# A change to a kernel

A Trainium2 kernel in raw Bass. Each change is traced through the code before it is run; then its result is given, and at the end why.

## The inputs

From the reference program:

~~~python
D_MODEL = 1024
BATCH = 1
SEQ = 1024
DEPTH = 1
MIX_WIDTH = D_MODEL
ATTN_WIDTH = MIX_WIDTH // 2
POOL_WIDTH = MIX_WIDTH - ATTN_WIDTH
HEAD_DIM = 64
N_HEADS = ATTN_WIDTH // HEAD_DIM
POOL_WINDOWS = (2, 4, 8, 16)
N_POOL_GROUPS = len(POOL_WINDOWS)
POOL_GROUP = POOL_WIDTH // N_POOL_GROUPS
D_FF = 4 * D_MODEL
PLE_DIM = 256
Q_BLOCK = 128
LN_EPS = 1e-5
RMS_EPS = 1e-6
DN_ALPHA = float((2 * DEPTH) ** 0.25)
DN_BETA = float((8 * DEPTH) ** -0.25)
PROJ_WIDTH = 3 * ATTN_WIDTH + POOL_WIDTH
_first_inputs = first_inputs
_narrow_inputs = first_inputs
CHUNK = 64
MIX_WIDTH_2 = D_MODEL
CONV_CH = MIX_WIDTH_2 // 2
CONV_WIDTH = 31
CONV_GROUPS = 8
HGRN_WIDTH = MIX_WIDTH_2 - CONV_CH
HGRN_HEADS = 4
HGRN_DK = HGRN_WIDTH // HGRN_HEADS
HGRN_DV = HGRN_WIDTH // HGRN_HEADS
IN_COLS = 2 * CONV_CH + 4 * HGRN_WIDTH
D_FF_2 = 4 * D_MODEL
GN_EPS = 1e-5
_first_inputs_2 = second_inputs
_narrow_inputs_2 = second_inputs
N_MEM = 256
EPS = 1e-6
MLSTM_HEADS = 4
QKV_BLOCK = 4
def setup_inputs(seed=0):
    out = dict(first_inputs(seed))
    for name, value in second_inputs(seed + 1).items():
        if name != "x":
            out[name + "_2"] = value
    for name, value in third_inputs(seed + 2).items():
        if name != "x":
            out[name + "_3"] = value
    return out
def setup_inputs(seed=0):
    import zlib
    import numpy as np
    out = dict(_drawn_inputs(seed))
    spreads = {}
    factors = {'g_norm_3': 2.792, 'conv_b_3': 10.27, 'g_head_3': 5.899, 'g_mem_3': 2.978}
    for name, (base, spread) in spreads.items():
        noise = np.random.default_rng([zlib.crc32(name.encode()), seed]).standard_normal(out[name].shape)
        drawn = base * np.exp(spread * noise) if base else spread * noise
        out[name] = __import__('jax').numpy.asarray(drawn.astype(out[name].dtype))
    for name, factor in factors.items():
        out[name] = (out[name] * factor).astype(out[name].dtype)
    return out
~~~

## The kernel

This version passes the check below. Parts that the changes do not touch are left out, as marked.

~~~python
import numpy as np
import concourse.bass as bass
import concourse.mybir as mybir
F32 = mybir.dt.float32
F32R = mybir.dt.float32r
ALU = mybir.AluOpType
ACT = mybir.ActivationFunctionType
AX = mybir.AxisListType
P = 128
S = 1024
D = 1024
NT = S // P
NK = D // P
HALF = 512
COLS = 512
# ... lines 16 to 29 left out
        self.sem, self.n = sem, 0
# ... lines 31 to 34 left out
class Weights:
# ... lines 36 to 39 left out
        self.issued = 0
        self.used = 0
# ... lines 42 to 46 left out
    def load(self, eng, wbuf, ap):
        n = self.issued
        if n >= 2:
            eng.wait_ge(self.mm_done, self.ends[n - 2])
        k = ap.shape[1]
        dst = wbuf[:, n % 2, 0:k, 0:ap.shape[2]] if len(ap.shape) == 3 else wbuf[:, n % 2].rearrange("p (k h) n -> p k h n", h=2)
        eng.dma_start(dst, ap).then_inc(self.loaded[n % 2], 16)
        self.issued += 1
def chunk(w, c, rows=0):
    return w[rows:rows + D, c * COLS:(c + 1) * COLS].rearrange("(k p) n -> p k n", p=P)
def pe_chunk(pe, m, lhs, rhs, n_out, wait_before=None):
    wt = m.wt
# ... lines 59 to 61 left out
    for g in range(n_out):
        G = wt.outs
# ... lines 64 to 73 left out
def pe_feature_chunk(pe, m, xT, width=S, **kw):
# ... lines 75 to 78 left out
def pe_token_chunk(pe, m, xT, tiles=NT, **kw):
# ... lines 80 to 100 left out
def pe_split_chunk(pe, m, x, x_high, w_high, at, feature, first=False, wait_before=None, halves_first=False):
    wt = m.wt
    slot = m.wbuf[:, wt.used % 2]
    for g in range(8):
        pe.wait_ge(m.split_done, at - 1 if first and g == 0 else at)
        G = wt.outs
        pe.wait_ge(wt.bank_free, G + 1)
        if wait_before:
            wait_before(g)
        for k in range(NK):
            if feature:
                tile, half = (g % 4, g // 4) if halves_first else (g // 2, g % 2)
                w = [t[:, k, tile * P:(tile + 1) * P] for t in (w_high, slot)]
                v = [high_of(t, k, half * HALF, (half + 1) * HALF) for t in (x_high, x)]
                mm = split_products(m, pe, m.bank[:, G % NBANK, :], w, v, k == 0, k == NK - 1)
            else:
                low = x(k) if callable(x) else x[:, k, :]
                v = [high_of(x_high, k, g * P, (g + 1) * P), low[:, g * P:(g + 1) * P]]
                mm = split_products(m, pe, m.bank[:, G % NBANK, :], v, [t[:, k, :] for t in (w_high, slot)], k == 0, k == NK - 1)
        mm.then_inc(wt.mm_done, 1)
        wt.outs += 1
    wt.used += 1
# ... lines 123 to 128 left out
class Norm:
    def __init__(self, m, name, eps, gain, offset, hi):
        self.m, self.eps, self.gain, self.offset, self.hi = m, eps, gain, offset, hi
        self.var_ready, self.root_ready, self.rows_ready, self.turned, self.copied, self.high, self.x_low, self.w_low_done = (
            m.sem(f"{name}_{s}") for s in ("var_ready", "root_ready", "rows_ready", "turned", "copied", "high", "x_low", "w_low"))
# ... lines 134 to 173 left out
    def tensor(self, pe, i):
        m = self.m
        pe.wait_ge(self.rows_ready, i + 1)
        for g in range(2):
# ... lines 178 to 182 left out
            t.then_inc(self.turned, 1)
# ... lines 184 to 207 left out
    def scalar_copy(self, act, i):
        m = self.m
        for k in range(NK):
            if k % 4 == 0:
                act.wait_ge(self.turned, 2 * i + k // 4 + 1)
            ins = act.activation(m.xT[:, k, i * P:(i + 1) * P], m.bank[:, 6 + k // 4, (k % 4) * P:(k % 4 + 1) * P],
                                 ACT.Identity, scale=self.gain[:, k:k + 1], bias=self.offset[:, k:k + 1])
            if k % 4 == 3:
                ins.then_inc(self.copied, 1)
# ... lines 217 to 225 left out
def pool_steps(m, pool, u, g, w, buf_a, buf_b, diff_ready):
    src, bufs, d = u[:, g, :], [buf_a, buf_b], 1
    while d < w:
# ... lines 229 to 231 left out
        pool.tensor_tensor(dst[:, d:S], src[:, d:S], src[:, 0:S - d], ALU.add).then_inc(m.pool_link.sem, 1)
# ... lines 233 to 244 left out
def add_product(dve, m, i, n, base):
    x = m.X[:, i, n * COLS:(n + 1) * COLS]
    G = base + i
    dve.wait_ge(m.wt.mm_done, G + 1)
    return dve.tensor_tensor(x, x, m.bank[:, G % NBANK, :], ALU.add)
class Modulation:
    UNITS, FIRST, BUFS = 24, 14, 7
    N = 2 * P
# ... lines 253 to 285 stand in the diff
            dve.scalar_tensor_tensor(total, w[:, k, :], self.m.c_act[:, k:k + 1], total, op0=ALU.mult,
                                     op1=ALU.add).then_inc(self.step if k < NK - 1 else self.done, 1)
# ... lines 288 to 294 stand in the diff
        m = self.m
        dve.tensor_tensor(m.mod[:, c0:c1], m.bank[:, bank, c0:c1], m.cols("b_ada", c0, c1 - c0), ALU.add).then_inc(self.taken, 1)
# ... lines 297 to 329 stand in the diff
    wt.plan([8, 8])
    base = wt.outs
    F.early, norm.lead = norm, F
    F.place(wt.used + 2, base + 16)
    x_high, w_high = m.R[1], [quarter(m.R[4], 0), m.extra[:].rearrange("p (k n) -> p k n", n=COLS)]
    n0 = wt.used
    ready, x_upper = m.sem("mix_out_1_w_split"), m.sem("mix_out_1_x_upper")
    M = m.modulation
    with nc.Block() as block:
        @block.sync
        def _(sp):
            for n in range(3, 7):
                M.load(sp, n)
            sp.wait_ge(M.done, 3)
            wt.load(sp, m.wbuf, chunk(a.w_out, 1))
            for i in range(4, NT):
                sp.dma_start(m.X[:, i, :], a.x0_spill[i]).then_inc(x_upper, 16)
            for n in range(7, M.FIRST):
                M.load(sp, n)
            wt.load(sp, m.wbuf, following[0])
# ... lines 350 to 352 left out
            wt.load(sp, m.wbuf, following[1])
            F.lead_sync(sp)
        @block.tensor
        def _(pe):
            TURN_AFTER = {0: (0,), 1: (1, 2), 2: (3, 4), 3: (5,), 4: (6,), 6: (7, 8), 7: (9,), 8: (10, 11), 9: (12, 13)}
            def products(c, before=None):
                slot = m.wbuf[:, (n0 + c) % 2]
                for g in range(NT):
                    G = wt.outs
# ... lines 362 to 379 left out
        def _(dve):
# ... lines 381 to 384 left out
            def add(i, n):
                G = base + NT * n + i
# ... lines 387 to 415 left out
            for i in range(NT):
                if i == 4:
                    dve.wait_ge(M.turned, M.FIRST)
# ... lines 419 to 431 left out
class SevenProducts:
# ... lines 433 to 441 left out
    def __init__(self, m, name, a, regions, first, scaled=False):
        self.m, self.name, self.scaled = m, name, scaled
# ... lines 444 to 450 left out
        self.stored = sems("stored_even", "stored_odd")
# ... lines 452 to 454 left out
        self.evicted, self.u_added = sems("evicted", "u_added")
# ... lines 456 to 477 left out
        self.w_high = [R4[:, r:r + 2, :].rearrange("p a (b n) -> p (a b) n", n=2 * P) for r in at]
# ... lines 479 to 482 left out
        self.total = [piece(XH, 7, 0), piece(XH, 7, 1)] + ([spare[:, 0, :], spare[:, 1, :]] if scaled else gb)
# ... lines 484 to 493 left out
        self.n0, self.base = n0, base
# ... lines 495 to 518 left out
        half, tile = g // 4, g % 4
# ... lines 520 to 560 left out
        sem, need = self.chunk_in(1 + i // 2)
# ... lines 562 to 576 left out
    def w_low(self, dve, i, parts):
        m = self.m
        for n in parts:
# ... lines 580 to 584 left out
            ins = low_part(m, dve, self.s_high[i % 2][n - 1], self.s_low[i % 2][n - 1])
# ... lines 586 to 598 left out
        for squares, tile, half in ((1, 0, 0), (2, 1, 0), (3, 2, 0), (4, 3, 0), (6, 1, 1)):
# ... lines 600 to 649 left out
        return sum(self.slice_of(k)[1] in ("P5", "P7", "P6", "P4") for k in range(n + 1))
def seven_product_feed_forward(nc, m, F, w_up, w_down, following, tail, x_spill, gain_offset=None, ahead=None):
    wt, piece, block_of = m.wt, F.piece, F.block
    n0, base = F.n0, F.base
# ... lines 654 to 661 left out
    M = m.modulation
    def stage(i):
        return F.stage[i % 2]
    def stored_after(i):
        return 16 * sum(7 if k < 12 else 4 for k in range(i % 2, i + 1, 2))
    with nc.Block() as block:
        @block.sync
        def _(sp):
            def store(sem, dst, src):
                sp.dma_start(dst, src).then_inc(sem, 16)
            def load_chunk(c):
# ... lines 673 to 676 left out
                sp.dma_start(m.wbuf[:, F.chunk_slot(c)], chunk(w_up, c)).then_inc(F.chunk_in(c)[0], 16)
            def store_pair(i, of=("C22", "C11", "C12", "C21")):
                pc, sem = stage(i), F.stored[i % 2]
                spill = [F.left_spill[t, 2 + i] for t in range(7)] if i < 12 else None
                for c in of:
# ... lines 682 to 688 left out
                    if i < 12:
                        if c == "C21":
                            for n_sum, (t, p) in enumerate(((3, 4), (4, 5), (5, 3), (6, 6))):
                                sp.wait_ge(F.h_sum, 4 * i + n_sum + 1)
                                store(sem, spill[t], pc[p])
                        store(sem, spill[{"C11": 0, "C21": 1, "C22": 2}[c]], pc[at])
                    else:
                        tile, half = {"C11": (0, 0), "C12": (0, 1), "C21": (1, 0), "C22": (1, 1)}[c]
                        store(sem, F.end_spill[2 * (i - 12) + tile][:, half * HALF:(half + 1) * HALF], pc[at])
# ... lines 698 to 706 left out
            for q in range(2):
                h, pc = F.first_h, F.first_sum
                spill = [F.left_spill[t, q] for t in range(7)]
# ... lines 710 to 729 left out
            for s in range(2):
                sp.wait_ge(F.stored[s], stored_after(12 - s))
# ... lines 732 to 750 left out
            if F.scaled:
# ... lines 752 to 755 left out
            for n in range(8, F.SLICES):
                if F.scaled and 9 <= n < 13:
                    load_row(n - 5)
                if F.scaled and n == 13:
                    load_raw(2, 0)
                if F.scaled and 14 <= n < 18:
# ... lines 762 to 772 left out
                if n == 52:
# ... lines 774 to 785 stand in the diff
                    sp.dma_start(end_h_low, F.end_spill.rearrange("t p n -> p t n")).then_inc(F.end_h_in, 16)
                load_left(n)
            wt.issued += 8
            sp.wait_ge(F.ready, F.SLICES)
            for i in [] if F.scaled else range(NT):
# ... lines 791 to 799 stand in the diff
                sp.wait_ge(tail.x_ready, i + 1)
                sp.dma_start(x_spill[i], m.X[:, i, :]).then_inc(m.half_out[i // 4], 16)
            wt.load(sp, m.wbuf, following[1])
# ... lines 803 to 870 left out
        def _(dve):
# ... lines 872 to 988 left out
                    due.setdefault(min(F.SLICES - 1, last + (4 + g if last + 7 < F.WIDE else 2 + g // 2)), []).append((Q, g))
            for n in range(2, F.SLICES):
# ... lines 991 to 998 stand in the diff
                if 37 <= n < 41:
# ... lines 1000 to 1017 left out
            dve.wait_ge(F.u_added, 12)
# ... lines 1019 to 1030 left out
        def _(act):
# ... lines 1032 to 1037 left out
            def p1(i):
                if i >= 2:
                    act.wait_ge(F.stored[i % 2], stored_after(i - 2))
# ... lines 1041 to 1105 left out
class FirstGates:
    LEAD = 3
    ORDER = [(0, 0), (0, 1), (0, 2), (0, 3), (1, 0), (0, 4), (1, 1), (0, 5),
             (1, 2), (0, 6), (1, 3), (0, 7), (1, 4), (1, 5), (1, 6), (1, 7)]
    def __init__(self, m, n0, base):
        self.m, self.n0, self.base = m, n0, base
        self.x_high, self.w_high = m.R[3], [quarter(m.R[4], h) for h in range(2)]
# ... lines 1113 to 1116 left out
    def load(self, sp, a):
        sp.dma_start(self.p_rows, a.p[0, 0].rearrange("(i p) n -> p i n", p=P)).then_inc(self.p_in, 16)
        sp.dma_start(self.w_ple, a.w_ple[0].rearrange("(k p) n -> p k n", p=P)).then_inc(self.p_in, 16)
# ... lines 1120 to 1143 left out
def per_layer_embedding(nc, m, a, G, following, V):
    wt = m.wt
    tail = Tail(m, "ln3", "layer norm", m.mod[:, 8:16], m.mod[:, 0:8], at=0)
    tail.xh, tail.junk = ([m.extra[:, (2 * n + b) * D:(2 * n + b + 1) * D] for b in range(2)] for n in range(2))
    x_high, w_high, ORDER = G.x_high, G.w_high, G.ORDER
    AHEAD = 12
    wt.plan([AHEAD, 16 - AHEAD])
    base, n0, split0 = wt.outs, wt.used, m.splits
    assert base == G.base and n0 == G.n0
    V.early = tail
    V.place(n0 + 2, base + 16, w_high[0])
    tail.split_ahead(V, V.n0, lambda i: x_high[:, :, i * P:(i + 1) * P], w_high[0])
    turned, copied, ple_done, ple_free = (m.sem(f"ple_{x}") for x in ("turned", "copied", "done", "bank_free"))
    p_in, p_rows, w_ple = G.p_in, G.p_rows, G.w_ple
    gate_ready, gated = G.gate_ready, G.gated
    gb = m.R[2][:, 0:2, :]
# ... lines 1160 to 1166 stand in the diff
            def spill(i):
                sp.wait_ge(tail.x_ready, i + 1)
                sp.dma_start(a.x_spill[i], m.X[:, i, :]).then_inc(m.spilled, 16)
            sp.wait_ge(turned, 4)
            for at, v in ((0, a.ln3_g), (1, a.ln3_b)):
                sp.dma_start(gb[:, at, :], v.partition_broadcast(P)).then_inc(gb_in, 16)
            wt.load(sp, m.wbuf, following[0])
            for i in range(6):
                spill(i)
            wt.load(sp, m.wbuf, following[1])
            for i in range(6, NT):
                spill(i)
        @block.tensor
        def _(pe):
            def turn_p():
                pe.wait_ge(p_in, 32)
                for k in range(2):
                    for half in range(2):
# ... lines 1185 to 1190 left out
                        t.then_inc(turned, 1)
            def ple(q):
                c, g = ORDER[q]
                if q >= 2:
                    pe.wait_ge(ple_free, q - 1)
                for k in range(2):
# ... lines 1197 to 1212 stand in the diff
                    pe.wait_ge(copied, 4)
                    for n in range(4):
                        ple(n)
                    pe.wait_ge(m.split_done, split0 + 1)
                if q >= 4:
                    ple(q)
                if q in TURN_BEFORE:
                    tail.turn(pe, TURN_BEFORE[q])
                G.product(pe, q)
            wt.used += 2
            wt.outs += 16
            for n in range(4):
                tail.turn(pe, 4 + n)
                V.lead_tensor(pe, n)
        @block.vector
        def _(dve):
            def take(q):
                c, i = ORDER[q]
                x = m.X[:, i, c * COLS:(c + 1) * COLS]
                dve.wait_ge(gate_ready, q + 1)
                dve.wait_ge(ple_done, q + 1)
                dve.tensor_tensor(gate[q % 4], gate[q % 4], m.bank[:, 4 + q % 2, :], ALU.mult).then_inc(ple_free, 1)
                dve.wait_ge(ple_free, q + 1)
                m.dve_link(dve, dve.tensor_tensor(x, x, gate[q % 4], ALU.add))
                dve.sem_inc(gated, 1)
            residual = m.norm_2.residual
            residual(dve, 0)
            split_weights(dve, m, n0 + 1, w_high[1])
# ... lines 1241 to 1248 stand in the diff
            def norm(i):
                tail.norm(dve, i, gb[:, 0, :], gb[:, 1, :])
            for q in range(4, 13):
                c, i = ORDER[q]
                take(q)
# ... lines 1254 to 1261 left out
            take(13)
# ... lines 1263 to 1267 left out
            take(14)
# ... lines 1269 to 1280 left out
        def _(act):
            for n in range(4):
                act.wait_ge(turned, n + 1)
# ... lines 1284 to 1307 left out
class Tail:
    LAG = 3
    splits_x = False
    def __init__(self, m, name, kind, gain, offset, gate=None, at=1):
        self.m, self.kind, self.gain, self.offset, self.gate, self.name = m, kind, gain, offset, gate, name
        self.stat_ready, self.root_ready, self.x_ready, self.x_root, self.rows_ready, self.turned, self.copied = (
            m.sem(f"{name}_{s}") for s in ("stat_ready", "root_ready", "x_ready", "x_root", "rows_ready", "turned", "copied"))
# ... lines 1315 to 1319 left out
    def split_ahead(self, lead, n, hi, w_high):
        m = self.m
        self.splits_x, self.lead, self.w_n, self.hi, self.w_high = True, lead, n, hi, w_high
        self.x_high, self.x_low, self.w_high_done, self.w_low_done = (
            m.sem(f"{self.name}_{s}") for s in ("x_high", "x_low", "w_high", "w_low"))
# ... lines 1325 to 1328 left out
    def to_high(self, dve, i):
        dve.wait_ge(self.copied, 2 * i + 2)
        high_part(self.m, dve, self.hi(i), self.tile(i)).then_inc(self.x_high, 1)
# ... lines 1332 to 1389 left out
    def rows(self, dve, i):
# ... lines 1391 to 1393 left out
        if i >= 2:
            dve.wait_ge(self.turned, 2 * i - 2)
        m.dve_link(dve, dve.reciprocal(xr[:, 2:3], xr[:, 1:2]))
        dve.tensor_scalar(self.xh[i % 2], m.X[:, i, :], xr[:, 2:3], None, ALU.mult).then_inc(self.rows_ready, 1)
    def turn(self, pe, i):
        m = self.m
        pe.wait_ge(self.rows_ready, i + 1)
        for g in range(2):
            if i >= 1:
                pe.wait_ge(self.copied, 2 * i + g - 1)
            for k in range(4):
                t = pe.transpose(m.bank[:, 6 + g, k * P:(k + 1) * P],
                                 self.xh[i % 2][:, (4 * g + k) * P:(4 * g + k + 1) * P], m.ident)
            t.then_inc(self.turned, 1)
# ... lines 1408 to 1430 left out
    def scalar_copy(self, act, i):
        m = self.m
        for k in range(NK):
            if k % 4 == 0:
                act.wait_ge(self.turned, 2 * i + k // 4 + 1)
            ins = act.activation(m.xT[:, k, i * P:(i + 1) * P], m.bank[:, 6 + k // 4, (k % 4) * P:(k % 4 + 1) * P],
                                 ACT.Identity, scale=self.gain[:, k:k + 1],
                                 bias=self.offset[:, k:k + 1] if self.offset is not None else 0.0)
            if k % 4 == 3:
                ins.then_inc(self.copied, 1)
# ... lines 1441 to 1458 left out
class FirstProjection:
# ... lines 1460 to 1462 left out
        self.n0, self.base, self.w_high = n0, base, w_high
    def product(self, pe, n):
        m, half, tile = self.m, n // 4, n % 4
        pe.wait_ge(m.wt.bank_free, self.base + n + 1)
        for k in range(NK):
            w = [t[:, k, tile * P:(tile + 1) * P] for t in (self.w_high, m.wbuf[:, self.n0 % 2])]
            v = [t[:, k, half * HALF:(half + 1) * HALF] for t in (self.x_high, m.xT)]
# ... lines 1470 to 1476 left out
class FirstValues(FirstProjection):
    def take(self, act, n):
        m, o = self.m, n % 4
        act.wait_ge(m.wt.mm_done, self.base + n + 1)
        act.activation(self.val[:, o, (n // 4) * HALF:(n // 4 + 1) * HALF], m.bank[:, (self.base + n) % NBANK, :],
                       ACT.Identity, bias=m.c("b_in_2", o)).then_inc(m.wt.bank_free, 1)
    def lead_scalar(self, act, n):
        self.take(act, n)
def project_2(nc, m, a, V, following):
    wt = m.wt
    wt.plan([8] * 6)
    base = wt.outs
    val, gate = m.R[2][:, 0:4, :], m.R[2][:, 4:8, :]
    q, fl, iv, g = m.R[3][:, 0:4, :], m.R[3][:, 4:8, :], m.i2, m.R[4][:, 4:8, :]
    irow = m.gb[:, 0, 0:HALF]
    irow_in, gated, tap = m.sem("b_i_in"), m.sem("conv_input"), m.sem("conv_tap")
# ... lines 1493 to 1505 stand in the diff
                wt.load(sp, m.wbuf, ap)
        @block.tensor
        def _(pe):
            pe.wait_ge(V.early.x_low, NT)
            for g in range(LEAD, 8):
# ... lines 1511 to 1517 stand in the diff
            for n in range(TAKEN, 8):
                V.take(act, n)
# ... lines 1520 to 1526 stand in the diff
                    act.activation(iv[:, o, :], src, ACT.Copy).then_inc(wt.bank_free, 1)
# ... lines 1528 to 1541 left out
        def _(dve):
            def split(c):
                if c == 4:
                    dve.wait_ge(wt.mm_done, base + 16)
                if c == 5:
# ... lines 1547 to 1553 stand in the diff
                dve.wait_ge(gated, k + 1)
                dve.tensor_scalar(gate[:, k, :], val[:, k, :], m.c("w_dw", (CONV_W - 1) * 4 + k), m.c("b_dw", k),
# ... lines 1556 to 1561 stand in the diff
                    dve.wait_ge(tap, n - 3)
                    y = gate[:, k, lag:S]
                    dve.scalar_tensor_tensor(y, val[:, k, 0:S - lag], m.c("w_dw", (CONV_W - 1 - lag) * 4 + k), y,
                                             op0=ALU.mult, op1=ALU.add).then_inc(tap, 1)
                    n += 1
def group_norm_and_hgrn(nc, m, a):
    wt = m.wt
# ... lines 1569 to 1571 left out
    ex = m.extra[:].rearrange("p (b s) -> p b s", s=S)
# ... lines 1573 to 1607 left out
    with nc.Block() as block:
# ... lines 1609 to 1620 left out
        def _(pe):
# ... lines 1622 to 1665 left out
            def turn(h):
                pe.wait_ge(s.ks_ready, h * NL + NL)
                if h == 0:
                    pe.wait_ge(s.gn_root, 8)
                else:
                    pe.wait_ge(s.ors_ready, 2 * h)
                for half in range(2):
                    for c in range(4):
                        t0 = (4 * half + c) * P
                        mm = pe.transpose(m.bank[:, 6 + half, c * P:(c + 1) * P], KN[:, t0:t0 + P], m.ident)
                    mm.then_inc(s.ke_turned, 1)
# ... lines 1677 to 1693 left out
            def sums(h):
# ... lines 1695 to 1720 left out
        def _(act):
# ... lines 1722 to 1744 left out
            def turned(h):
# ... lines 1746 to 1804 left out
        def _(dve):
# ... lines 1806 to 1863 left out
            def take(h, l):
                L = h * NL + l
                dve.wait_ge(s.att_done, L + 1)
                if L >= 1:
                    dve.wait_ge(s.masked, L)
                if l == 0 and h >= 1:
                    dve.wait_ge(s.av_done, h)
                dve.copy_predicated(att.rearrange("p (c t) -> p c t", t=P), where[:, l:l + 1, :].broadcast_to([P, NT, P]),
                                    m.bank[:, 2 * (L % 2):2 * (L % 2) + 2, :].rearrange("p b (c t) -> p (b c) t", t=P))\
                    .then_inc(s.masked, 1)
# ... lines 1874 to 1931 left out
def mix_out_2(nc, m, a, following, F):
    wt = m.wt
    tail = Tail(m, "post_mix", "gated rms", m.mod[:, 32:40], m.mod[:, 24:32], gate=m.gb[:, 0, :], at=0)
    x_high, w_high = m.R[1], [m.extra[:].rearrange("p (k n) -> p k n", n=COLS), quarter(m.R[4], 1)]
    wt.plan([8, 8])
    base, split0 = wt.outs, m.splits
    F.early = tail
    F.place(wt.used + 2, base + 16)
    tail.split_ahead(F, wt.used + 2, lambda i: m.R[2][:, :, i * P:(i + 1) * P], F.first_w_high)
    with nc.Block() as block:
# ... lines 1942 to 1956 left out
        def _(dve):
# ... lines 1958 to 1963 left out
            for n in range(2):
                for i in range(NT):
                    G = base + 8 * n + i
# ... lines 1967 to 1975 left out
N_MEM = 256
# ... lines 1977 to 1982 left out
class FirstQueries(FirstProjection):
# ... lines 1984 to 1986 left out
    def take(self, act, n):
        m = self.m
        act.wait_ge(m.wt.mm_done, self.base + n + 1)
        act.activation(self.dest(m, n), m.bank[:, (self.base + n) % NBANK, :], ACT.Copy,
                       scale=A_DIM ** -0.5 if n < 8 else 1.0).then_inc(m.wt.bank_free, 1)
# ... lines 1992 to 1997 left out
def project_attention(nc, m, a, Q, following):
    wt = m.wt
    wt.plan([8] * 4)
    base = wt.outs
# ... lines 2002 to 2006 left out
    tables_in, swapped, turned = m.sem("rope_tables_in"), m.sem("rope_swapped"), m.sem("rope_turned")
    spare = m.extra[:].rearrange("p (k n) -> p k n", n=COLS)
    w_high = [None, quarter(m.R[3], 0), quarter(m.R[3], 1), quarter(m.R[4], 0)]
    n0, split0 = wt.used, m.splits
    LEAD, TAKEN = 4, 3
    with nc.Block() as block:
# ... lines 2013 to 2057 left out
        def _(dve):
            def turn(u):
                h = slice((u // 4 % 2) * HALF, (u // 4 % 2 + 1) * HALF)
                dve.wait_ge(swapped, u + 1)
                dve.tensor_tensor(tmp[u % 2], m.bank[:, 4 + u % 2, :], sin[:, h], ALU.mult).then_inc(m.dve_link.sem, 1)
                m.dve_link.n += 1
                m.dve_link(dve, dve.tensor_tensor(part(u), part(u), cos[:, h], ALU.mult))
                dve.tensor_tensor(part(u), part(u), tmp[u % 2], ALU.add).then_inc(turned, 1)
# ... lines 2066 to 2077 left out
def dilated_attention(nc, m, a, chunks, following):
    wt = m.wt
# ... lines 2080 to 2083 left out
    SB, PT = [T[:, 1, :], T[:, 2, :]], [T[:, 3, :], T[:, 4, :]]
    stage = [T[:, 5, 0:HALF], T[:, 5, HALF:S]]
    F = Names()
    F.n0, F.base, F.split0 = wt.used, wt.outs, m.splits
# ... lines 2088 to 2093 left out
    F.feature = [f for _, f in chunks]
# ... lines 2095 to 2097 left out
    F.high = [[spare[:, j, :] for j in range(NK)], rest]
# ... lines 2099 to 2101 left out
    N = len(units)
    tab, s_done, max_ready, exp_ready, scaled, turned, copied, o_done, y_ready = (
        m.sem(f"da_{x}") for x in ("table_in", "scores", "max", "exp", "scaled", "turned", "copied", "out_done", "out"))
    F.w_high_ready, F.w_split, staged, m.stage_out = (
        m.sem("da_w_high_ready"), m.sem("da_w_split"), m.sem("da_staged"), [m.sem(f"da_stage_out_{b}") for b in range(2)])
    halves = lambda t: 1 if t < 4 else 2
    turns = [sum(halves(t) for _, t in units[:n + 1]) for n in range(N)]
    st = m.da_stat
    with nc.Block() as block:
# ... lines 2111 to 2126 left out
        def _(pe):
# ... lines 2128 to 2140 left out
            def turn(n, g):
                h, t = units[n]
                if g == 0:
                    pe.wait_ge(scaled, n + 1)
                    if n >= 1:
                        pe.wait_ge(copied, turns[n - 1])
                else:
                    pe.wait_ge(copied, turns[n] - 1)
                for j in range(4 * g, min(t + 1, 4 * g + 4)):
                    mm = pe.transpose(m.bank[:, TURN_BANK, (j % 4) * P:(j % 4 + 1) * P],
                                      SB[n % 2][:, j * P:(j + 1) * P], m.ident)
                mm.then_inc(turned, 1)
# ... lines 2153 to 2181 left out
        def _(act):
# ... lines 2183 to 2190 left out
            for n in range(N + 2):
# ... lines 2192 to 2198 left out
                if n < NG:
# ... lines 2200 to 2204 left out
                    else:
                        if n >= GATE:
                            ins = act.activation(stage[n % 2], m.bank[:, 6 + n % 2, :], ACT.Tanh, scale=0.5)
                        else:
                            ins = act.activation(stage[n % 2], m.bank[:, 6 + n % 2, :], ACT.Copy)
# ... lines 2210 to 2277 left out
def cross_attention(nc, m, a, following):
    wt = m.wt
    wt.plan([4, MEM_T, 8])
    base = wt.outs
    qx, y, yd = m.R[2][:, 0:4, :], m.R[2][:, 4:8, :], m.R[3][:, 4:8, :]
    y_high = m.R[1]
    w_high = [m.extra[:].rearrange("p (k n) -> p k n", n=COLS), quarter(m.R[3], 0)]
# ... lines 2285 to 2289 left out
    SB, PT = [T[:, 6, :], T[:, 7, :]], [T[:, 0, :], T[:, 1, :]]
    xs = m.xa_stat
    rows, turned, copied, s_done, max_ready, exp_ready, p_ready, w_turned, w_copied, o_done = (
        m.sem(f"xa_{x}") for x in ("rows", "turned", "copied", "scores", "max", "exp",
                                   "weights", "w_turned", "w_copied", "out_done"))
# ... lines 2295 to 2298 left out
    n0 = wt.used
# ... lines 2300 to 2304 left out
    with nc.Block() as block:
# ... lines 2306 to 2331 left out
        def _(pe):
# ... lines 2333 to 2343 left out
            def mem_values(i):
                G = wt.outs
# ... lines 2346 to 2353 left out
            def product(g):
                G = wt.outs
# ... lines 2356 to 2378 left out
            def turn(t):
                pe.wait_ge(p_ready, t + 1)
                for g in range(2):
                    if t:
                        pe.wait_ge(w_copied, 2 * (t - 1) + g + 1)
                    for j in range(4):
                        mm = pe.transpose(m.bank[:, 4 + g, j * P:(j + 1) * P],
                                          SB[t % 2][:, (4 * g + j) * P:(4 * g + j + 1) * P], m.ident)
                    mm.then_inc(w_turned, 1)
# ... lines 2388 to 2413 left out
        def _(act):
# ... lines 2415 to 2425 left out
            for n in range(4):
                G = base + n
# ... lines 2428 to 2509 left out
    wt = m.wt
    wt.plan([8])
    base = wt.outs
# ... lines 2513 to 2518 left out
    rows, rows2 = m.gb[:, 0, :], m.gb[:, 1, :]
# ... lines 2520 to 2534 left out
    s.v_ready, s.gates_done, s.spilled = (
        m.sem("ml_v_ready"), m.sem("ml_gates_done"), [m.sem(f"ml_spilled_{b}") for b in range(2)])
    s.sx_ready = m.sem("ml_sx_ready")
    w_high = quarter(m.R[3], 0)
    n0, split0 = wt.used, m.splits
# ... lines 2540 to 2760 left out
def mlstm(nc, m, a, following):
    wt = m.wt
    wt.plan([8] * 2)
    base = wt.outs
    n0, split0 = wt.used, m.splits
# ... lines 2766 to 2770 left out
    w_high = [v[:, :, 0:COLS], m.extra[:].rearrange("p (k n) -> p k n", n=COLS)]
# ... lines 2772 to 2807 left out
    s.y_high, s.y_split, s.w_high, s.w_split = (
        m.sem("mx_y_high"), m.sem("mx_y_split"), m.sem("mx_w_high"), m.sem("mx_w_split"))
    s.x_ready, s.x_root, s.final, s.g_final_in = (
        m.sem("mo_x_ready"), m.sem("mo_x_root"), m.sem("mo_final"), m.sem("mo_g_final_in"))
    stored = [m.sem(f"stored_{b}") for b in range(2)]
    units = [(j, h) for j in range(NT) for h in range(M_HEADS)]
    N = len(units)
# ... lines 2815 to 2831 left out
    with nc.Block() as block:
# ... lines 2833 to 2860 left out
        def _(pe):
# ... lines 2862 to 2873 left out
            def turns(n):
                j, h = units[n]
                if n >= 2 and n - 2 < NU:
                    pe.wait_ge(s.kg_ready, n - 1)
                elif n >= 2:
                    pe.wait_ge(s.kg_ready, NU)
                if n - 2 >= TURN:
                    pe.wait_ge(s.headed, n - 1 - TURN)
                if n >= TURN:
                    turn_h(n - TURN)
                if n < NU:
                    for c in range(2):
                        mm = pe.transpose(m.bank[:, n % 2, c * P:(c + 1) * P],
                                          k[:, 2 * h + c, j * P:(j + 1) * P], m.ident)
                    mm.then_inc(s.k_turned, 1)
# ... lines 2889 to 2934 left out
            def products(c, g):
                G = wt.outs
# ... lines 2937 to 2957 left out
        def _(act):
# ... lines 2959 to 2986 left out
            def head(u):
                j, h = units[u]
                act.wait_ge(s.h_turned, u + 1)
                for c in range(2):
                    ins = act.activation(y[:, 2 * h + c, j * P:(j + 1) * P], turn_place(u, c), ACT.Copy,
# ... lines 2992 to 3033 left out
        def _(dve):
# ... lines 3035 to 3102 left out
            def close(j):
                dve.wait_ge(s.skipped, j + 1)
                dve.wait_ge(s.z_in[j % 2], 32 * (j // 2 + 1))
                for n in range(2):
                    part = tile(y, j)[:, 4 * n:4 * n + 4, :]
                    ins = dve.scalar_tensor_tensor(part, part, 0.5, z_of(j, n), op0=ALU.mult, op1=ALU.mult)
# ... lines 3109 to 3175 left out
    wt = m.wt
# ... lines 3177 to 3194 left out
        mm = split_products(m, pe, m.bank[:, 6 + n % 2, :], w, v, k == 0, k == NK - 1)
    mm.then_inc(wt.mm_done, 1)
def embed_attention_1(nc, m, a, following):
    wt = m.wt
# ... lines 3199 to 3201 left out
    rows = m.R[2][:, 0, 0:3 * P].rearrange("p (a n) -> p a n", n=P)
# ... lines 3203 to 3262 left out
    rows_in, rows_turned, x_out = m.sem("b1_rows_in"), m.sem("b1_rows_turned"), m.sem("b1_x_out")
# ... lines 3264 to 3268 left out
    s.weights, s.turned, s.copied, s.av_done = (m.sem(f"a1_{x}") for x in ("weights", "turned", "copied", "values_done"))
    s.ones, s.scanned = m.sem("a1_ones"), m.sem("a1_scanned")
# ... lines 3271 to 3277 left out
    M = m.modulation
    with nc.Block() as block:
# ... lines 3280 to 3316 left out
        def _(pe):
# ... lines 3318 to 3368 left out
            def turn(i):
                n, c, gi, t, odd, w, at, top = where(i)
                pe.wait_ge(s.weights, i + 1)
                if i >= 2:
                    pe.wait_ge(s.copied, i - 1)
                for j in range(w // P):
                    mm = pe.transpose(m.bank[:, 4 + i % 2, j * P:(j + 1) * P], hit[n % 3][:, at + j * P:at + (j + 1) * P], m.ident)
                mm.then_inc(s.turned, 1)
# ... lines 3377 to 3389 left out
            def sums(gi):
# ... lines 3391 to 3434 left out
        def _(act):
# ... lines 3436 to 3477 left out
            def take(gi):
                pair, half = groups[gi]
                act.wait_ge(s.av_done, last_part[gi] + 1)
                if gi >= 1:
                    act.wait_ge(s.mixed, gi)
                act.activation(sq, m.bank[:, 6 + gi % 2, :], ACT.Square).then_inc(s.sq_ready, 1)
                act.activation(mixT[:, pair, half * HALF:(half + 1) * HALF], m.bank[:, 6 + gi % 2, :], ACT.Copy).then_inc(s.out_taken, 1)
# ... lines 3485 to 3689 left out
    half = ROPE_DIM // 2
# ... lines 3691 to 3713 left out
def build(nc, a):
    with nc.allow_non_contiguous_dma(reason="weight chunks"):
        def sem(name):
            return nc.alloc_semaphore(name)
# ... lines 3718 to 3720 left out
        m.sem, m.pe = sem, nc.tensor
        m.wt = Weights(nc, sem)
# ... lines 3723 to 3729 left out
        m.R = [sb_split(f"region{r}", NK, S) for r in range(5)]
        m.wbuf = sb_split("weight_chunks", 2, NK, COLS)
        m.gb = sb_split("gain_offset", 2, D)
        m.cst = sb_split("constants", 7, P)
        m.extra = sb_split("extra", 4 * S)
        m.ident, m.ones, m.cap, m.headmean = (m.cst[:, t, :] for t in (0, 1, 5, 6))
# ... lines 3736 to 3739 left out
        m.bank = nc.alloc_psum_tensor("banks", [P, 8, HALF], F32)
# ... lines 3741 to 3747 left out
        m.c_act, m.mod, m.xroot, m.lbt = sb("silu_c", 8)[:], sb("modulation", 48)[:], sb("x_root", 2, 3)[:], sb("lower_bound", 12)[:]
# ... lines 3749 to 3763 left out
        m.mask4, m.blk, m.wgate = sb("mask4", 32)[:], sb("blocks", 3, NK, 4)[:], sb("w_gate", 24, 8)[:]
        m.chunk_gain, m.chunk_decay = (m.poolfix[:, 2 * b:2 * b + 2, :].rearrange("p a n -> p (a n)") for b in range(2))
# ... lines 3766 to 3772 stand in the diff
        m.half_out = [m.spilled, sem("x_upper_half_out")]
        m.mix_out = [sem(f"x_after_mix_out_{b}") for b in range(2)]
        a.left_spill = nc.dram_tensor("left_spill", (7, 14, P, HALF), F32, kind="Internal").ap()
        a.end_spill = nc.dram_tensor("end_spill", (4, P, S), F32, kind="Internal").ap()
        a.x_spill = nc.dram_tensor("x_spill", (NT, P, D), F32, kind="Internal").ap()
        m.cols = lambda name, k, n: m.col[:, where[name] + k:where[name] + k + n]
        stages(nc, m, a)
def name_regions(m):
    m.X, m.xT, m.Y = m.R[0], m.R[1], m.R[3]
# ... lines 3782 to 3784 left out
    m.R[a], m.R[b] = m.R[b], m.R[a]
    name_regions(m)
def stages(nc, m, a):
    own = nc.snapshot_sems()
    m.mix_high, m.mix_split, m.wout_split = m.sem("b1_mix_high"), m.sem("b1_mix_split"), m.sem("b1_w_out_split")
    m.x_again, m.modulation = m.sem("b1_x_again"), Modulation(m, a)
    first = nc.snapshot_sems()
    embed_attention_1(nc, m, a, [chunk(a.w_out, 0)])
# ... lines 3793 to 3795 left out
    mix_out_1(nc, m, a, [chunk(a.w_up, c) for c in range(2)], ff_1)
# ... lines 3797 to 3803 left out
    values.x_high, values.val = m.R[3], m.R[2][:, 0:4, :]
# ... lines 3805 to 3816 left out
    queries.early, queries.x_high = tail_2, m.R[2]
# ... lines 3818 to 3837 left out
    a.ln3_b, a.c_2, a.w_ada_2 = t["ln3_b"][0], t["c_2"][0], t["w_ada_2"][0]
    a.b_ada_2, a.g_pre_mix_2, a.w_in_2 = t["b_ada_2"][0], t["g_pre_mix_2"][0], t["w_in_2"][0]
# ... lines 3840 to 3884 left out
~~~

## The check

Each version is built for the chip and then run in the instruction-level simulator with its race detector on. The run must end, and the outputs must be finite and agree with the reference within bounds. A version can fail by a data race, a semaphore race, a deadlock, NaN or inf, wrong values, a read of memory that it has not written, or a refusal by the build. The simulator fills memory that was never written with NaN and refuses most reads of bytes that still belong to an earlier tile.

## Change 1, to the kernel above

~~~diff
--- before.py
+++ after.py
@@ -253,33 +253,30 @@
     def __init__(self, m, a):
         self.m = m
         self.w = a.w_ada_2.rearrange("(k p) (c n) -> c p k n", p=P, n=self.N)
-        self.w_half = a.w_ada_2.rearrange("(h k p) (c n) -> c h p k n", h=2, p=P, n=self.N)
         slot_0, r3 = m.wbuf[:, 0].rearrange("p k n -> p (k n)"), m.R[3][:].rearrange("p k n -> p (k n)")
         at = [(m.extra[:], 0), (slot_0, 0), (slot_0, 1)] + [(r3, b) for b in range(4)]
         self.buf = [t[:, b * 2 * S:(b + 1) * 2 * S].rearrange("p (k n) -> p k n", n=self.N) for t, b in at]
         self.sums = m.gb[:].rearrange("p a (b n) -> p (a b) n", n=self.N)
-        self.half_buf = [m.extra[:, (2 + b) * S:(3 + b) * S].rearrange("p (k n) -> p k n", n=self.N) for b in range(2)]
-        self.half_sum = m.cst[:, 2:6, :].rearrange("p (a b) n -> p a (b n)", b=2)
         self.loaded = [m.sem(f"modulation_in_{b}") for b in range(self.BUFS)]
         self.step, self.done, self.turned, self.taken = (m.sem(f"modulation_{x}") for x in ("step", "done", "turned", "taken"))
-        self.half_in = [m.sem(f"modulation_half_in_{b}") for b in range(2)]
-        self.half_step, self.half_done, self.half_out, self.rows_in = (
-            m.sem(f"modulation_{x}") for x in ("half_step", "half_done", "half_out", "rows_in"))
-        self.spill = a.mod_spill
-        self.rows = m.extra[:, 0:(self.UNITS - self.FIRST) * self.N].rearrange("p (j n) -> p j n", n=self.N)
     def buf_of(self, n):
         return n if n < 7 else 3 + (n - 3) % 4
     def uses(self, n):
-        return 1 if n < 7 else 1 + (n - 3) // 4
+        return sum(self.buf_of(k) == self.buf_of(n) for k in range(n + 1))
+    def again(self):
+        r3 = self.m.R[3][:].rearrange("p k n -> p (k n)")
+        self.buf[3:] = [r3[:, b * 2 * S:(b + 1) * 2 * S].rearrange("p (k n) -> p k n", n=self.N) for b in range(4)]
+    def sum_of(self, n):
+        return self.sums[:, n % 8 if n < self.FIRST else 4 + n % 4, :]
     def load(self, sp, n):
         if n >= 7:
             sp.wait_ge(self.done, n - 3)
         sp.dma_start(self.buf[self.buf_of(n)], self.w[n]).then_inc(self.loaded[self.buf_of(n)], 16)
     def unit(self, dve, n):
-        w, total = self.buf[self.buf_of(n)], self.sums[:, n % 8, :]
+        w, total = self.buf[self.buf_of(n)], self.sum_of(n)
         dve.wait_ge(self.loaded[self.buf_of(n)], 16 * self.uses(n))
         if n >= 8:
-            dve.wait_ge(self.turned, n - 7)
+            dve.wait_ge(self.turned, n - 7 if n < self.FIRST else n - 3)
         dve.tensor_scalar(total, w[:, 0, :], self.m.c_act[:, 0:1], None, ALU.mult).then_inc(self.step, 1)
         for k in range(1, NK):
             dve.wait_ge(self.step, 7 * n + k)
@@ -288,7 +285,7 @@
     def turn(self, pe, n):
         pe.wait_ge(self.done, n + 1)
         for t in range(2):
-            mm = pe.matmul(self.m.bank[:, 5, 2 * n + t:2 * n + t + 1], self.sums[:, n % 8, t * P:(t + 1) * P],
+            mm = pe.matmul(self.m.bank[:, 5, 2 * n + t:2 * n + t + 1], self.sum_of(n)[:, t * P:(t + 1) * P],
                            self.m.ones[:, 0:1], start=True, stop=True, skip_group_check=True)
         mm.then_inc(self.turned, 1)
     def take(self, dve, bank, c0, c1, at, gain, n):
@@ -297,33 +294,6 @@
         dve.wait_ge(self.taken, n + 1)
         part = m.mod[:, at:at + 8]
         m.dve_link(dve, dve.scalar_tensor_tensor(part, part, 1.0, m.cols(gain, 0, 8), op0=ALU.add, op1=ALU.mult))
-    def load_half(self, sp, n):
-        if n >= 2:
-            sp.wait_ge(self.half_done, n - 1)
-        sp.dma_start(self.half_buf[n % 2], self.w_half[self.FIRST + n // 2, n % 2]).then_inc(self.half_in[n % 2], 16)
-    def half(self, dve, n):
-        u, h = n // 2, n % 2
-        w, total = self.half_buf[h], self.half_sum[:, u % 2, :]
-        dve.wait_ge(self.half_in[h], 16 * (u + 1))
-        if h == 0 and u >= 2:
-            dve.wait_ge(self.half_out, 16 * (u - 1))
-        for k in range(4):
-            c = self.m.c_act[:, 4 * h + k:4 * h + k + 1]
-            if k:
-                dve.wait_ge(self.half_step, 3 * n + k)
-            elif h:
-                dve.wait_ge(self.half_done, n)
-            if h == 0 and k == 0:
-                ins = dve.tensor_scalar(total, w[:, 0, :], c, None, ALU.mult)
-            else:
-                ins = dve.scalar_tensor_tensor(total, w[:, k, :], c, total, op0=ALU.mult, op1=ALU.add)
-            ins.then_inc(self.half_step if k < 3 else self.half_done, 1)
-    def store(self, sp, u):
-        sp.wait_ge(self.half_done, 2 * u + 2)
-        sp.dma_start(self.spill[u], self.half_sum[:, u % 2, :]).then_inc(self.half_out, 16)
-    def load_rows(self, sp):
-        sp.wait_ge(self.half_out, 16 * (self.UNITS - self.FIRST))
-        sp.dma_start(self.rows, self.spill.rearrange("j p n -> p j n")).then_inc(self.rows_in, 16)
 def mix_out_1(nc, m, a, following, F):
     wt = m.wt
     norm = Norm(m, "ln1", LN_EPS, m.cols("ln1_g", 0, 8), m.cols("ln1_b", 0, 8), lambda i: m.R[3][:, :, i * P:(i + 1) * P])
@@ -774,12 +744,6 @@
                     sp.wait_ge(F.ready, 49)
                     load_raw(2, 1)
                     load_raw(3, 1)
-                if F.scaled and 41 <= n < 81 and n % 2:
-                    if n == 41:
-                        sp.wait_ge(F.stored[1], stored_after(13))
-                    M.load_half(sp, (n - 41) // 2)
-                if F.scaled and 48 <= n <= 84 and n % 4 == 0:
-                    M.store(sp, (n - 48) // 4)
                 if n == 84:
                     sp.wait_ge(F.stored[1], stored_after(13))
                     sp.wait_ge(F.slice_done, 80)
@@ -791,9 +755,6 @@
                 if i == NT - 1:
                     sp.wait_ge(F.u_added, 12)
                 sp.dma_start(m.X[:, i, :], x_spill[i]).then_inc(x_back[i], 16)
-            if F.scaled:
-                sp.wait_ge(F.u_added, 12)
-                M.load_rows(sp)
             tail.sync(sp)
             wt.load(sp, m.wbuf, following[0])
             for i in [] if F.scaled else range(NT):
@@ -991,8 +952,6 @@
                 prepare(n)
                 if F.scaled and n in RESIDUAL_AT:
                     residual(RESIDUAL_AT.index(n))
-                if F.scaled and 44 <= n < 84 and n % 2 == 0:
-                    M.half(dve, (n - 44) // 2)
                 for Q, g in due.get(n, []):
                     if Q < 13:
                         evict(Q, g)
@@ -1160,7 +1119,6 @@
     p_T = m.R[2][:, 2:4, :]
     gate = G.gate
     gb_in = m.sem("ple_gain_offset_in")
-    M, mod_done = m.modulation, m.sem("ple_mod_done")
     with nc.Block() as block:
         @block.sync
         def _(sp):
@@ -1197,16 +1155,8 @@
                     mm = pe.matmul(m.bank[:, 4 + q % 2, :], p_T[:, k, g * P:(g + 1) * P],
                                    w_ple[:, k, c * COLS:(c + 1) * COLS], start=(k == 0), stop=(k == 1))
                 mm.then_inc(ple_done, 1)
-            def modulation():
-                pe.wait_ge(M.rows_in, 16)
-                for c in range(2 * M.FIRST, 2 * M.UNITS):
-                    j = c - 2 * M.FIRST
-                    mm = pe.matmul(m.bank[:, 7, c:c + 1], M.rows[:, j // 2, j % 2 * P:(j % 2 + 1) * P], m.ones[:, 0:1],
-                                   start=True, stop=True, skip_group_check=True)
-                mm.then_inc(mod_done, 1)
             TURN_BEFORE = {8: 0, 10: 1, 12: 2, 14: 3}
             pe.wait_ge(G.early.x_low, NT)
-            modulation()
             for q in range(G.LEAD, 16):
                 if q == 4:
                     turn_p()
@@ -1241,8 +1191,6 @@
             m.splits += 1
             for i in range(1, 5):
                 residual(dve, i)
-            dve.wait_ge(mod_done, 1)
-            M.take(dve, 7, 2 * M.FIRST, 2 * M.UNITS, 32, "g_pre_ffn", 1)
             for q in range(4):
                 take(q)
             dve.wait_ge(gb_in, 32)
@@ -1493,13 +1441,24 @@
     spare = m.extra[:].rearrange("p (k n) -> p k n", n=COLS)
     x_high, w_high = m.X, [None, quarter(m.R[4], 1), spare, quarter(m.R[4], 0), quarter(m.R[4], 1), spare]
     n0, split0 = wt.used, m.splits
-    assert base == V.base and n0 == V.n0
+    assert base == V.base and n0 == V.n0 and wt.issued - wt.used == 2
     LEAD, TAKEN = 4, 3
+    M = m.modulation
+    M.again()
     with nc.Block() as block:
         @block.sync
         def _(sp):
             sp.dma_start(irow, a.b_in_2[4 * HALF:5 * HALF].partition_broadcast(P)).then_inc(irow_in, 16)
-            for c in range(wt.issued - wt.used, 6):
+            sp.wait_ge(m.spilled, 16 * NT)
+            for n in range(14, 17):
+                M.load(sp, n)
+            wt.load(sp, m.wbuf, chunk(a.w_in_2, 2))
+            for n in range(17, 21):
+                M.load(sp, n)
+            wt.load(sp, m.wbuf, chunk(a.w_in_2, 3))
+            for n in range(21, M.UNITS):
+                M.load(sp, n)
+            for c in range(4, 6):
                 wt.load(sp, m.wbuf, chunk(a.w_in_2, c))
             sp.wait_ge(wt.mm_done, base + 48)
             for ap in following:
@@ -1511,7 +1470,13 @@
                 V.product(pe, g)
             wt.used += 1
             wt.outs += 8
-            for c in range(1, 6):
+            TURN_BEFORE = {0: (14, 15), 1: (16,), 2: (17,), 3: (18,), 5: (19, 20), 6: (21,), 7: (22,)}
+            def turns(g):
+                for n in TURN_BEFORE.get(g, ()):
+                    M.turn(pe, n)
+            pe_split_chunk(pe, m, m.xT, x_high, w_high[1], split0 + 1, True, wait_before=turns)
+            M.turn(pe, 23)
+            for c in range(2, 6):
                 pe_split_chunk(pe, m, m.xT, x_high, w_high[c], split0 + c, c != 4)
         @block.scalar
         def _(act):
@@ -1520,7 +1485,7 @@
             for n in range(8, 48):
                 c, o = n // 8, n % 8
                 if n == 16:
-                    act.wait_ge(m.spilled, 16 * NT)
+                    act.wait_ge(M.done, M.UNITS)
                 act.wait_ge(wt.mm_done, base + n + 1)
                 src = m.bank[:, (base + n) % NBANK, :]
                 if c == 4:
@@ -1547,7 +1512,11 @@
                     dve.wait_ge(wt.mm_done, base + 24)
                 split_weights(dve, m, n0 + c, w_high[c])
             split(1)
+            for n in range(14, 18):
+                M.unit(dve, n)
             split(2)
+            for n in range(18, M.UNITS):
+                M.unit(dve, n)
             m.splits += 5
             n = 0
             for k in range(4):
@@ -1556,6 +1525,9 @@
                                   ALU.mult, ALU.add).then_inc(tap, 1)
                 n += 1
             for lag in range(1, CONV_W):
+                if lag == 2:
+                    dve.wait_ge(M.turned, M.UNITS)
+                    M.take(dve, 5, 2 * M.FIRST, 2 * M.UNITS, 32, "g_pre_ffn", 1)
                 if lag in (2, 12, 20):
                     split({2: 3, 12: 4, 20: 5}[lag])
                 for k in range(4):
@@ -3766,7 +3738,6 @@
         m.bgate, m.a_cols, m.em_cols, m.den = sb("b_gate", 1)[:], sb("a_columns", 32)[:], sb("exp_m_columns", 32)[:], sb("den", 2)[:]
         a.f_spill = nc.dram_tensor("f_spill", (64, P, HALF), F32, kind="Internal").ap()
         a.x0_spill = nc.dram_tensor("x0_spill", (NT, P, D), F32, kind="Internal").ap()
-        a.mod_spill = nc.dram_tensor("modulation_parts", (Modulation.UNITS - Modulation.FIRST, P, Modulation.N), F32, kind="Internal").ap()
         a.sx_spill = nc.dram_tensor("sx_spill", (NK, P, S), F32, kind="Internal").ap()
         m.split_done, m.splits = sem("split_done"), 0
         m.spilled, m.x_back = sem("x_spilled"), sem("x_back")
~~~

### Trace

**Step 1. Inventory.**
- `Modulation.__init__`, `uses`, `again`, `sum_of`: the half-unit buffers, spill and semaphores go. `buf[3:]` can be rebound to the present `m.R[3]`. Sums of units 14..23 use slots 4..7 of `m.gb`.
- `unit`, `turn`: they use `sum_of`, and the `turned` wait becomes n - 3 for n >= 14.
- `load_half`, `half`, `store`, `load_rows`: removed.
- `seven_product_feed_forward`: three sync pieces and one vector call removed.
- `per_layer_embedding`: the bank 7 matmuls, `mod_done` and the take removed.
- `project_2` sync: waits for `m.spilled`, then loads units 14..23 between weight chunks 2 and 3 and after 3.
- `project_2` tensor: turns 14..22 inside chunk 1, and 23 after it, into bank 5.
- `project_2` scalar: at n == 16 it waits for `M.done` 24 instead of `m.spilled`.
- `project_2` vector: units around `split(2)`, and the take before lag 2.
- `build`: `a.mod_spill` removed.

**Step 2. Removed blocks.** `half_in`, `half_step`, `half_done`, `half_out`, `rows_in` and `mod_done` lose producers and waiters together: `modulation()` and the `mod_done` wait go with `load_rows`. Columns 28..47 of `m.mod` are now written in `project_2`. The PLE tail reads `m.mod[:, 8:16]` and `m.mod[:, 0:8]`, both from units below 14. `mix_out_2` reads 24..39, and it is a later function. No early reader appears in the printed lines.

**Step 3. Buffers and counts.** `buf_of(14)` = 3 + 11 % 4 = 6, 15 gives 3, 16 gives 4, 17 gives 5, 18 gives 6, 23 gives 3. `uses(14)` counts k = 6, 10, 14, so 3, and the wait is `loaded[6]` >= 48. For 23, k = 3, 7, 11, 15, 19, 23 gives 6, so 96. Each buffer is 2048 of the 8192 elements of a region. Step values: unit 14 begins at 98 and its k = 1 waits for 99, which its own `tensor_scalar` supplies; k = 7 waits for 105, the seventh increment. These agree.

**Step 4. Sums.** Does `m.gb` collide with `irow`? `irow` is `m.gb[:, 0, 0:HALF]`, the first two of eight 256-wide slots. Units 14, 15, 16, 17 take slots 6, 7, 4, 5, all in `m.gb[:, 1, :]`. Unit 18 reuses slot 6 and waits for `turned` >= 15, which covers the turn of 14. The slots are disjoint from `irow`, and reuse is ordered.

**Step 5. Region 3 against the queries.** Scalar writes `q` and `fl` in `m.R[3]` from n = 16. `act.wait_ge(M.done, M.UNITS)` holds those writes until all units have read their buffers. The spill of the old X is covered by `sp.wait_ge(m.spilled, 16 * NT)` before the first `M.load`. `M.done` 24 implies that the loads happened, and so the spill. The swap itself and the handling of semaphores between stages are in lines left out, so nothing is concluded about them.

**Step 6. Bank 5.** Unit 14 writes columns 28 and 29 and unit 23 writes 46 and 47, each with `start=True, stop=True`. The take waits for `turned` 24, then reads 28:48. The value of `NBANK` is left out. `per_layer_embedding` writes banks 4 and 5 beside its gate products, which fits products staying below bank 4. Vector reads bank 5 only after the last turn.

**Step 7. Weight queue positions.** The new assert demands `wt.issued - wt.used == 2`, so chunks n0 and n0 + 1 are already issued. `load` says `if n >= 2: eng.wait_ge(self.mm_done, self.ends[n - 2])`. With `wt.plan([8] * 6)` the ends for this stage are base + 8, base + 16 and so on; the body of `plan` is left out, but eight increments per chunk are what the products give.
- Chunk 2 is n0 + 2 and waits for ends[n0] = base + 8.
- Chunk 3 is n0 + 3 and waits for ends[n0 + 1] = base + 16, the last product of chunk 1. It must wait for this, since it overwrites the slot that chunk 1 reads.

**Step 8. Sync, first trips.** `M.load(14)` waits for `done` >= 11, 15 for 12, 16 for 13; all hold with 14 units finished. Chunk 2 waits for base + 8. Tensor gives it through `V.product` for g = 4..7, which needs no unit. Then 17 waits for `done` >= 14, 18 for 15, 19 for 16, 20 for 17. Vector supplies these: `split(1)`, then units 14, 15, 16 and 17. No circle here.

**Step 9. Tensor in chunk 1.** `pe_split_chunk` runs `wait_before(g)` before the products of g, and `mm_done` rises after them.
- g = 0: turns 14 and 15 need `done` 16. Supplied.
- g = 1: 16 needs `done` 17. g = 2: 17 needs 18. Supplied; load 17 waited only for base + 8 and `done` 14.
- g = 3: 18 needs 19. Vector first runs `split(2)` on chunk 2, already loaded, then unit 18, whose load waited for `done` 15. Supplied.
- g = 4: no turn.
- g = 5: 19 and 20 need `done` 21. Both loads come before chunk 3 in the sync list. Supplied.
- g = 6: turn 21 executes `pe.wait_ge(self.done, n + 1)`, that is `done` >= 22.

**Step 10. Can unit 21 be finished before g = 6?** Vector's unit 21 waits for `loaded[5]`, with `buf_of(21)` = 3 + 18 % 4 = 5 and `uses` = 5 (k = 5, 9, 13, 17, 21), so 80. That fifth increment comes only from `M.load(sp, 21)`, in `for n in range(21, M.UNITS)`. This loop stands after `wt.load(sp, m.wbuf, chunk(a.w_in_2, 3))`. Sync is therefore held at `mm_done` >= base + 16. Tensor has finished g = 0..5 of chunk 1, so `mm_done` is base + 14, and it stands before the products of g = 6.

The circle is: Tensor g = 6 waits for `done` 22; Vector unit 21 waits for `loaded[5]` 80; sync's load of 21 stands behind `mm_done` base + 16; that value needs Tensor's g = 6 and g = 7.

**Step 11. Can something else break it?** No other printed line loads unit 21 or increments `loaded[5]`. `mm_done` in this block comes from `V.product` and `pe_split_chunk`. Leading products do not help: the lead covers chunk 0 only (g = 0..3, with `range(LEAD, 8)` here). Sync is one list of waits in program order, so `M.load(21)` cannot pass the chunk 3 wait. Scalar is not the blocker at g = 6: it handles n up to 13 without `M.done`, which frees the banks. It later stops at n = 16 on `M.done` 24, which also never comes.

**Step 12. Remaining places.** The take waits for `turned` 24 before lag 2 and would be fine if the turns ran. `M.turn(pe, 23)` after chunk 1 would not be a problem alone. `turns` at g = 7 for unit 22 has the same fault as g = 6.

**Step 13. Weighing.** The circle of step 10 depends on no timing: every schedule reaches `done` 21 and `mm_done` base + 14 and stays there. The region and semaphore lifetimes left open in step 5 are only possibilities. The forecast is a deadlock in `project_2`, at the turn of unit 21 before the seventh output of chunk 1.

Verdict before the run: it deadlocks (chance of passing: 3 in 100).

### Result

The version deadlocked.

~~~text
DeadlockException: Deadlock detected!
simulate(): machine quiescent with 43 timeline(s) still parked — deadlock:
  core 0 I-12346: parked on SemWait { wait: SyncWait { sync_type: semaphore, id: 102, ant_name: Some("mm_done"), wait_mode: sem_ge_imm, wait_value: Some(112), wait_reg: None }, receive_overhead_ns: 0 }
  core 0 I-12645: parked on SemWait { wait: SyncWait { sync_type: semaphore, id: 126, ant_name: Some("modulation_done"), wait_mode: sem_ge_imm, wait_value: Some(22), wait_reg: None }, receive_overhead_ns: 29 }
~~~

## Trying a fix

Step 10 found this fault. The message's `modulation_done` 22 is Tensor's wait for unit 21, and `mm_done` 112 is likely sync's chunk 3 wait at base + 16; only two of 43 parked timelines are shown. The loads of units 21 to 23 must precede chunk 3.

~~~diff
--- before.py
+++ after.py
@@ -1454,9 +1454,7 @@
                 M.load(sp, n)
             wt.load(sp, m.wbuf, chunk(a.w_in_2, 2))
-            for n in range(17, 21):
+            for n in range(17, M.UNITS):
                 M.load(sp, n)
             wt.load(sp, m.wbuf, chunk(a.w_in_2, 3))
-            for n in range(21, M.UNITS):
-                M.load(sp, n)
             for c in range(4, 6):
                 wt.load(sp, m.wbuf, chunk(a.w_in_2, c))
~~~

Loads 21, 22 and 23 wait for `done` 18, 19 and 20. Vector's units up to 19 supply these, and need `turned` 16 at most, from g = 0. Units 21 to 23 need `turned` 18 to 20, from g = 2, 3 and 5, so the turns at g = 6 and g = 7 can run. The remaining risk is a lifetime in the left-out lines or a fault after the take, which the deadlock hid. Chance of passing: 85 in 100.

The patched version passed the check.

The run confirms that the reordered loads end the deadlock and that no later fault appears in the simulated check; the patched version was not run on a chip. It cures the fault and gives up no part of the change. "The loads of units 21 to 23 must precede chunk 3" is too wide: unit 23 is turned after chunk 1, so its load could have stayed behind.

## Why change 1 failed

A load on which a chunk's last output depends, here through Tensor's wait for a turn, must not be queued behind a wait for that output. The rule comes from `self.ends[n - 2]` in `load`, with sync's waits taken in program order. Before the change, `project_2` held no modulation loads, so chunk 3's wait stood before none of them.

A chip would hang too (not run): the Trainium skill's page on debugging hangs lists unsatisfiable semaphore waits as a cause, and its DMA page puts a DMA's semaphore wait on the issuing sequencer.

The trace in hindsight. The forecast of the trace was right, and steps 9 and 10 decided it, by setting `done` 22 against a load that sits behind base + 16.

Step 11 is false where it says scalar "later stops at n = 16 on `M.done` 24". With `mm_done` held at base + 14, scalar parks at n = 14 on base + 15 and never reaches n = 16. Its words that no other printed line "increments `loaded[5]`" are false too: the loads of units 5, 9, 13 and 17 do, as step 10 counts, but none of them gives the fifth increment. Step 1 is also wrong where it puts the loads of units 14 to 23 all between chunks 2 and 3 and after 3: units 14 to 16 are loaded before chunk 2, as step 8 has it.

Step 7 rested on the left-out body of `plan`. Step 6 guessed the product banks, and step 5 left the region swap and stage semaphores open. The patched version keeps those lines and passes, so none of them fails the simulated check.

To carry over. When loads share a queue with a weight load that waits for a chunk's last product, check that every load that must arrive before that product can run is issued before that wait.
